# A change to a kernel

A Trainium2 kernel in raw Bass. Each change is traced through the code before it is run; then its result is given, and at the end why.

## The inputs

From the reference program:

~~~python
D_MODEL = 1024
BATCH = 1
SEQ = 1024
DEPTH = 1
GDN_HEADS = 4
GDN_HEAD_DIM = 128
GDN_WIDTH = GDN_HEADS * GDN_HEAD_DIM
GDN_CONV = 4
GDN_CHUNK = 64
DIL_HEADS = 8
DIL_HEAD_DIM = 64
DIL_WIDTH = DIL_HEADS * DIL_HEAD_DIM
DIL_PATTERNS = ((128, 1), (512, 4), (2048, 16))
BAND_BLOCK = 128
MIX_WIDTH = GDN_WIDTH + DIL_WIDTH
IN_COLS = 3 * GDN_WIDTH + GDN_WIDTH + 2 * GDN_HEADS + 3 * DIL_WIDTH
D_FF = 2816
FFN_CONV = 3
EPS = 1e-6
D_MIX = D_MODEL
D_A = D_MIX // 2
D_B = D_MIX - D_A
CHUNK = 128
H_A = 4
HD_A = D_A // H_A
H_B = 4
HD_B = D_B // H_B
CONV_W = 31
D_FF_2 = 4 * D_MODEL
IN_COLS_2 = 2 * D_A + 2 * D_B
_drawn_inputs = setup_inputs
def setup_inputs(seed=0):
    out = dict(first_inputs(seed))
    for name, value in second_inputs(seed + 1).items():
        if name != "x":
            out[name + "_2"] = value
    return out
def setup_inputs(seed=0):
    import zlib
    import numpy as np
    out = dict(_drawn_inputs(seed))
    spreads = {}
    factors = {'norm1_w': 3.159,
     'gdn_norm_w': 5.619,
     'norm2_w': 3.696,
     'sgu_ln_g_2': 4.012,
     'sgu_ln_b_2': 8.0,
     'conv_b_2': 3.793,
     'conv_ln_g_2': 2.751,
     'conv_ln_b_2': 7.267}
    for name, (base, spread) in spreads.items():
        noise = np.random.default_rng([zlib.crc32(name.encode()), seed]).standard_normal(out[name].shape)
        drawn = base * np.exp(spread * noise) if base else spread * noise
        out[name] = __import__('jax').numpy.asarray(drawn.astype(out[name].dtype))
    for name, factor in factors.items():
        out[name] = (out[name] * factor).astype(out[name].dtype)
    return out
~~~

## The kernel

This version passes the check below. Parts that the changes do not touch are left out, as marked.

~~~python
from contextlib import ExitStack
import numpy as np
import concourse.bass as bass
from concourse import mybir
F32 = mybir.dt.float32
F32R = mybir.dt.float32r
ACT = mybir.ActivationFunctionType
ALU = mybir.AluOpType
AX_X = mybir.AxisListType.X
P = 128
D = 1024
S = 1024
KT = D // P
TT = S // P
HALF = 512
EPS = 1e-6
GH = 4
# ... lines 18 to 20 left out
LEVELS = 7
# ... lines 22 to 24 left out
U_QKVB, U_QKV, U_Z, U_OUT1 = 0, 12, 24, 28
# ... lines 26 to 31 left out
T_EQ, T_IK, T_BP, T_G, T_NGC, T_NGAM, T_GE, T_KE, T_N = 0, 4, 8, 12, 16, 20, 24, 28, 32
# ... lines 33 to 60 left out
        self.tile, self.bank, self.act = {}, {}, {}
        self.singles, self.groups, self.shared = [], [], []
        self.at, self.matmul_us, self.vector_us = U_OUT1, 0.0, 0.0
# ... lines 64 to 264 left out
class Mixers:
    TILES = (4, 7, 0, 3), (5, 6, 1, 2)
# ... lines 267 to 378 left out
        engine = {name: e for e, names in self.ON.items() for name in names}
        after = {stage: [] for stage in self.needs}
# ... lines 381 to 396 left out
        self.at = {}
# ... lines 398 to 419 left out
    def in_order(self, after, missing):
        done, todo = [], [stage for stage, n in missing.items() if not n]
        while todo:
            stage = todo.pop()
            done.append(stage)
            for w in after[stage]:
                missing[w] -= 1
                if not missing[w]:
                    todo.append(w)
        return done
def program(nc, a, out):
    ctx = ExitStack()
    with ctx:
        def dram(name, shape):
            return nc.dram_tensor(name, shape, F32, kind="Internal").ap()
        x_s, qkvz_s, qkvb_s = dram("x_s", [P, KT, S]), dram("qkvz_s", [P, 16, S]), dram("qkvb_s", [P, 12, S])
        wl_s = dram("wl_s", [P, 3 * FF1, D])
        def sb(name, shape, dt=F32, where=ctx):
            return where.enter_context(nc.sbuf_tensor(name, shape, dt))
        def sem(name):
            return ctx.enter_context(nc.semaphore(name))
        PS = ctx.enter_context(nc.psum_tensor("PS", [P, 8, HALF], F32))
# ... lines 442 to 448 left out
        ident = sb("ident", [P, P])
# ... lines 450 to 452 left out
        bah, bal, baw = sb("bah", [P, 8, 8], F32R), sb("bal", [P, 8, 8], F32R), sb("baw", [P, 8, 8])
        tab = sb("tab", [P, TT, T_N])
        raw = sb("raw", [P, 2, D])
# ... lines 456 to 475 stand in the diff
            pack = sb("pack", [P, 4, P], where=z)
        with ExitStack() as z:
            st = sb("st", [P, 4, S], where=z)
            cacc = sb("cacc", [P, 2, S], where=z)
            sqb = sb("sqb", [P, S], where=z)
            tmpt = cacc[:, 0, 0:HALF].rearrange("p (a b) -> p a b", b=64)
        with ExitStack() as z:
            sb("before_sqt", [P, 11, S], where=z)
            sqt = sb("sqt", [P, 2, S], where=z)
            diag = sb("diag", [P, TT, P], where=z)
            hf = sb("hf", [P, 2, S], where=z)
        with ExitStack() as z:
            fh, fl = sb("fh", [P, 3, HALF], F32R, where=z), sb("fl", [P, 3, HALF], F32R, where=z)
            ubuf = sb("ubuf", [P, HALF + 2], where=z)
            tail = sb("tail", [P, 2 * FF1, 2], where=z)
            gc, uc = sb("gc", [P, HALF], where=z), sb("uc", [P, HALF], where=z)
            nacc, sq = sb("nacc", [P, HALF], where=z), sb("sq", [P, HALF], where=z)
            rinv = sb("rinv", [P, HALF], where=z)
            hn = sb("hn", [P, 2, HALF], where=z)
            cg = sb("cg", [P, 6, HALF + 30], where=z)
            vg, vt = sb("vg", [P, GH, HALF], where=z), sb("vt", [P, 4, HALF], where=z)
            sgwt, bias = sb("sgwt", [P, GH, P], where=z), sb("bias", [P, GH, P], where=z)
            sgb, cs = sb("sgb", [P, HALF], where=z), sb("cs", [P, HALF], where=z)
# ... lines 499 to 504 left out
        def span(a):
            return slice(a * HALF, a * HALF + HALF)
# ... lines 507 to 537 left out
            return sum(1 for m in sent if m < k and m % 4 == k % 4)
        def final_bank(a, t):
            return 6 if a == 0 else (6, 0, 2, 4)[t]
        names = """const_loaded rows_loaded pack_loaded par_mm par_ready consts_set xt_mm x_written x_spilled w_hi w_lo
# ... lines 542 to 548 stand in the diff
            h_x h_hi h_lo v_gelu v_turned v_copied v_neg v_ssq v_n m_mm m_b g_sig g_ready c_tap c_sum
            c_cen c_sq c_n c_silu u_gelu u_mul fin_mm fin_evac
            sg_mm gate_set halo sgu_loaded final_loaded""".split()
        s = {n: sem(n) for n in names}
        w_loaded = [sem(f"w_loaded{i}") for i in range(2)]
        st_free = [sem(f"st_free{i}") for i in range(4)]
        ch_loaded = [sem(f"ch_loaded{i}") for i in range(2)]
        pair_loaded = [sem(f"pair_loaded{i}") for i in range(2)]
        out_moved = [sem(f"out_moved{i}") for i in range(4)]
        tile_moved = [sem(f"tile_moved{i}") for i in range(4)]
        def end_phase(eng, n):
            eng.drain().then_inc(s["phase_end"], 1)
            eng.wait_ge(s["phase_end"], 5 * n)
        w_in, w_out, w_up, w_down = a["w_in"][0], a["w_out"][0], a["w_up"][0], a["w_down"][0]
        w_in2, w_out2, w_ff1, w_ff2 = a["w_in_2"][0], a["w_out_2"][0], a["w_ff1_2"][0], a["w_ff2_2"][0]
        def cols(w, c):
            return w.rearrange("(k p) n -> p k n", p=P)[:, :, bass.ds(c, P)]
# ... lines 566 to 570 left out
        def soft(j):
            return sm[:] if j % 2 == 0 else raw[:]
# ... lines 573 to 579 left out
        def _(sp):
            def load(k, src, m=0, i=0, down=False):
                if k >= 2:
                    sp.wait_ge(s["w_lo"], k - 1 + m * i)
                dst = raw[:, k % 2] if down else raw[:, k % 2].rearrange("p (k n) -> p k n", k=KT)
                sp.dma_start(dst, src).then_inc(w_loaded[k % 2], 16)
            for i in range(4):
                sp.dma_start(xin[:, 2 * i:2 * i + 2], a["x"][0].rearrange("(t p) d -> p t d", p=P)[:, 2 * i:2 * i + 2])\
                    .then_inc(tile_moved[i], 16)
            for dst, src in ((ident, a["c_ident"]), (triu, a["c_triu"])):
                sp.dma_start(dst[:], src).then_inc(s["const_loaded"], 16)
            n = 0
            for name, lo in (("norm1_w", C_N1), ("norm2_w", C_N2), ("final_norm_w", C_NF), ("norm1_g_2", C_M1),
                             ("norm2_g_2", C_M2), ("final_g_2", C_MF)):
                v = a[name] if len(a[name].shape) == 1 else a[name][0]
                sp.dma_start(pack[lo:lo + 8, 0], v.rearrange("(r p) -> r p", p=P)).then_inc(s["pack_loaded"], 16)
            sp.dma_start(pack[C_CONV:C_CONV + 48, 0],
                         a["conv_qkv_w"][0].rearrange("a (r p) -> (a r) p", p=P)).then_inc(s["pack_loaded"], 16)
            for name, lo in (("conv_b_2", C_CB), ("conv_ln_g_2", C_LG), ("conv_ln_b_2", C_LB),
                             ("sgu_ln_g_2", C_SG), ("sgu_ln_b_2", C_SB)):
                sp.dma_start(pack[lo:lo + 4, 0], a[name][0].rearrange("(r p) -> r p", p=P)).then_inc(s["pack_loaded"], 16)
            sp.dma_start(pack[C_GN:C_GN + 1, 0], a["gdn_norm_w"]).then_inc(s["pack_loaded"], 16)
            ff = a["ffn_conv_w"][0].rearrange("a (r p) -> (a r) p", p=P)
            sp.dma_start(pack[0:88, 1], ff[0:88, :]).then_inc(s["pack_loaded"], 16)
            sp.dma_start(pack[0:44, 2], ff[88:132, :]).then_inc(s["pack_loaded"], 16)
            sp.dma_start(pack[0:124, 3], a["conv_w_2"][0].rearrange("a (r p) -> (a r) p", p=P)).then_inc(s["pack_loaded"], 16)
            for dst, src in ((small[:, 0:4], a["dt_bias"][0]), (small[:, 4:8], a["a_log"][0])):
                sp.dma_start(dst, src.partition_broadcast(P)).then_inc(s["rows_loaded"], 16)
            sp.dma_start(baw[:], w_in.rearrange("(k p) n -> p k n", p=P)[:, :, 2048:2056]).then_inc(s["ba_loaded"], 16)
            for n in range(12):
                load(U_QKVB + n, cols(w_in, 2056 + P * n))
# ... lines 611 to 621 stand in the diff
                sp.dma_start(ch[:, c % 2], qkvz_s[:, :, c * P:(c + 1) * P]).then_inc(ch_loaded[c % 2], 16)
# ... lines 623 to 641 stand in the diff
                        .then_inc(tile_moved[2 * a_ + m], 16)
                if a_ == 0:
                    for n in range(2, 4):
                        load(U_OUT1 + n, cols(w_out, P * n))
            sp.dma_start(blocks(vt[:, 0]), a["sgu_w_2"][0].rearrange("h t s -> t h s")).then_inc(s["sgu_loaded"], 16)
            sp.dma_start(blocks(vt[:, 1]), a["sgu_b_2"][0].partition_broadcast(P)).then_inc(s["sgu_loaded"], 16)
            def load(k, src, down=False):
                if k - 2 in kept:
                    sp.wait_ge(s["w_hi"], k - 1)
                else:
                    sp.wait_ge(s["w_lo"], dense.split_before(k - 1))
                dst = raw[:, k % 2] if down else raw[:, k % 2].rearrange("p (k n) -> p k n", k=KT)
                sp.dma_start(dst, src).then_inc(w_loaded[k % 2], 16)
                back(k - 1)
            def back(k):
                if k in kept:
                    sp.wait_ge(s["w_used"], k - 3)
                    if sent_before(k):
                        sp.wait_ge(st_free[k % 4], 112 + 16 * sent_before(k))
                    sp.dma_start(wl[:, k % 4].bitcast(F32), wl_s[:, kept[k]]).then_inc(tile_moved[k % 4], 16)
            for stage in dense.order:
                if stage[0] == "out":
                    k, n = unit_of[stage], stage[3]
                    if k >= U_OUT1 + 4:
                        load(k, cols(w_out if stage[1] == 1 else w_out2, n * P))
                elif stage[0] == "gate":
                    load(unit_of[stage], cols(w_up, stage[2] * P))
                elif stage[0] == "up":
                    load(unit_of[stage], cols(w_up, (FF1 + stage[2]) * P))
                elif stage[0] == "ffn2":
                    load(unit_of[stage], cols(w_ff1, stage[2] * P))
                elif stage[0] == "u":
                    load(unit_of[stage], cols(w_in2, stage[2] * P))
                elif stage[0] == "v":
                    load(unit_of[stage], cols(w_in2, (GH + stage[2]) * P))
                elif stage[0] == "val":
                    load(unit_of[stage], cols(w_in2, (2 * GH + stage[2]) * P))
                elif stage[0] == "sig":
                    load(unit_of[stage], cols(w_in2, (3 * GH + stage[2]) * P))
                elif stage[0] == "group" and stage[4] == 0:
                    k, p = unit_of[("down",) + stage[1:4]], stage[3]
                    for m in range(2):
                        load(k + m, rows(w_down if stage[1] == 1 else w_ff2, (2 * p + m) * P), down=True)
            back(U_DENSE - 1)
            for b in range(4):
                sp.wait_ge(out_moved[b], 32)
        @block.gpsimd
        def _(pool):
# ... lines 690 to 693 left out
            nc.gpsimd.memset(ones[:], 1.0).then_inc(s["consts_set"], 1)
            pool.wait_ge(s["const_loaded"], 32)
            pool.wait_ge(s["x_written"], KT)
            pool.dma_start(x_s, x[:]).then_inc(s["x_spilled"], 16)
            norm_halves(0)
            for n in range(12):
                pool.wait_ge(s["st_written"], n + 1)
                pool.dma_start(qkvb_s[:, n], st[:, n % 4]).then_inc(st_free[n % 4], 16)
            with pool.Fori(0, 3) as i:
# ... lines 703 to 708 stand in the diff
            for b in range(4):
# ... lines 710 to 718 stand in the diff
                if stage[0] == "prep" and stage[1] in sent:
                    k = stage[1]
                    pool.wait_ge(s["w_lo"], dense.split_before(k + 1))
                    pool.dma_start(wl_s[:, sent[k]], wl[:, k % 4].bitcast(F32)).then_inc(st_free[k % 4], 16)
                elif stage == ("clow", 0, 3):
                    pool.wait_ge(s["h_lo"], count("h_lo", *stage))
                    nc.gpsimd.tensor_copy(cg[:, 2:6, 0:30], cg[:, 2:6, HALF:HALF + 30]).then_inc(s["halo"], 1)
# ... lines 726 to 729 left out
                elif stage[0] == "fturn":
                    a_, t = stage[1:]
                    pool.wait_ge(s["fin_evac"], count("fin_evac", *stage))
                    at = a_ * HALF + t * P
                    pool.dma_start(out[0, at:at + P, :], out_tile(t)).then_inc(out_moved[t], 16)
        @block.scalar
        def _(act):
# ... lines 737 to 769 left out
            for n in range(12):
                prep(n + 2, (n + 2) % 4)
                act.wait_ge(s["w_used"], n + 1)
                if n >= 4:
                    act.wait_ge(st_free[n % 4], 16 * (n // 4))
                A(st[:, n % 4], acc(n % 2), ACT.Copy, scale=(0.125 if n < 4 else 1.0)).then_inc(s["st_written"], 1)
            act.wait_ge(s["st_written"], 12)
            A(sqb[:], st[:, 3], ACT.Square).then_inc(s["sq_init"], 1)
            with act.Fori(0, 3) as i:
                for u in range(4):
                    prep(U_QKV + u + 2, (u + 2) % 4, 4, i)
                    act.wait_ge(s["w_used"], U_QKV + u + 1 + 4 * i)
# ... lines 782 to 784 left out
                    act.wait_ge(st_free[u], 48 + 16 * i)
# ... lines 786 to 788 left out
                    A(sqb[:], st[:, u], ACT.Square).then_inc(s["st_written"], 1)
            act.wait_ge(s["ba_mm"], 1)
            A(cacc[0:8, 1, :], acc(2)[0:8], ACT.Copy).then_inc(s["ba_copied"], 1)
            for n in range(4):
                prep(U_Z + n + 2, (n + 2) % 4)
                act.wait_ge(s["w_used"], U_Z + n + 1)
                act.wait_ge(st_free[n], 96)
                A(st[:, n], acc(n % 2), ACT.Silu).then_inc(s["st_written"], 1)
# ... lines 797 to 801 left out
                    A(tmpt[:, 3, 0:32], tmpt[:, 2, 0:32], ACT.Sigmoid).then_inc(s["tab_act"], 1)
                    A(tmpt[:, 5, 0:32], tmpt[:, 4, 32:64], ACT.Exp, scale=-1.0).then_inc(s["tab_act"], 1)
                    A(small[:, 24:28], small[:, 4:8], ACT.Exp).then_inc(s["tab_act"], 1)
# ... lines 805 to 811 stand in the diff
                if name == "gam":
                    act.wait_ge(s["d_ready"], c + 1)
                    if c:
                        act.wait_ge(s["qd_ready"], c)
                    A(G["gam"][:], heads(1), ACT.Exp).then_inc(s["gam_ready"], 1)
                elif name == "E":
                    act.wait_ge(s["d_ready"], c + 1)
                    A(G["E"][:], G["E"][:], ACT.Exp).then_inc(s["e_ready"], 1)
                elif name == "half":
                    act.wait_ge(s["lev_t"], 6 * c + 6)
                    if c:
                        act.wait_ge(s["u_mm"], c)
                    else:
                        act.wait_ge(s["consts_set"], 2)
                    for r in range(2):
                        q = slice(64 * r, 64 * r + 64)
                        last = A(G["TTf"][q, :, q], G["TTT"][q, 1], ACT.Copy)
                    last.then_inc(s["tf_ready"], 1)
                elif name == "cp6":
                    act.wait_ge(s["lev_w"], 7 * c + 7)
                    if c:
                        act.wait_ge(s["u_mm"], c)
                    A(G["TTf"][0:64, :, 64:128], corner[0:64], ACT.Copy).then_inc(s["tx_ready"], 1)
                elif name == "ke":
                    act.wait_ge(s["kT_mm"], c + 1)
                    if c:
                        act.wait_ge(s["su_mm"], c)
                    for h in range(GH):
                        last = A(G["ke"][:, h], heads(2)[:, h], ACT.Copy, scale=tab[:, c, T_KE + h:T_KE + h + 1])
                    last.then_inc(s["ke_ready"], 1)
                elif name == "uc":
                    act.wait_ge(s["u_mm"], c + 1)
                    if c:
                        act.wait_ge(s["o_mm"], c)
                        act.wait_ge(s["su_mm"], c)
                    A(G["u"][:], heads(0), ACT.Copy).then_inc(s["u_ready"], 1)
                elif name == "sq":
                    act.wait_ge(s["o_mm"], c + 1)
# ... lines 850 to 852 left out
                    for h in range(GH):
                        A(junk[:, h], heads(2)[:, h], ACT.Square, accum_out=oc[:, 0, h:h + 1]).then_inc(s["o_sq"], 1)
                elif name == "osd":
                    act.wait_ge(s["o_v"], c + 1)
                    A(oc[:, 2], oc[:, 1], ACT.Sqrt).then_inc(s["o_sd"], 1)
                elif name == "oh":
                    act.wait_ge(s["og_ready"], c + 1)
                    A(hh[:, 0:GH, c * P:(c + 1) * P], G["og"][:], ACT.Copy).then_inc(s["oh_ready"], 1)
                elif name == "vb":
# ... lines 862 to 864 left out
                    A(vb[:, i % 2].rearrange("p t d -> p (t d)"), PS[:, 3:5, :].rearrange("p a b -> p (a b)"), ACT.Copy)\
                        .then_inc(s["vb_ready"], 1)
                elif name == "exp":
# ... lines 868 to 870 left out
                    A(soft(j)[:, e, 0:n], soft(j)[:, e, 0:n], ACT.Exp, bias=ac[:, 1, 2 * j + e:2 * j + e + 1],
                      accum_out=ac[:, 2, 2 * j + e:2 * j + e + 1]).then_inc(s["s_exp"], 1)
                elif name == "pt":
                    j, m, e = stage[2:]
                    lo, hi, _ = mixers.keys(c, j, m)
# ... lines 876 to 879 left out
                    A(pt[:, e, 0:hi - lo], PS[:, 5 + e, 0:hi - lo], ACT.Copy).then_inc(s["p_evac"], 1)
                elif name == "bhi":
                    j = stage[2]
# ... lines 883 to 889 stand in the diff
                bank = PS[:, bank_of[stage][0], :]
                act.wait_ge(s["w_used"], unit_of[stage] + 1)
                if done_before:
                    act.wait_ge(s["f_two"], done_before)
                A(ubuf[:, 2:HALF + 2], bank, ACT.Copy)
                if a_ == 0:
                    A(tail[:, J, :], bank[:, HALF - 2:HALF], ACT.Copy)
# ... lines 897 to 905 left out
            for stage in dense.order:
# ... lines 907 to 1014 left out
                elif name == "cmean":
# ... lines 1016 to 1020 left out
                    A(cs[:], cg[:, q, 0:HALF], ACT.Square).then_inc(s["c_sq"], 1)
# ... lines 1022 to 1036 left out
        def _(dve):
# ... lines 1038 to 1054 left out
            def norm_inverse(r):
                if r:
                    dve.wait_ge(s["n_cols"], r)
                else:
                    dve.wait_ge(s["n_sq"], TT)
# ... lines 1060 to 1062 left out
            def norm_diagonal(r):
                norm_inverse(r)
                TTo(diag[:], again(ident[:], TT), first(small[:, 24:32], P), ALU.mult).then_inc(s["n_diag"], 1)
# ... lines 1066 to 1143 left out
            done(STT(tab[:, :, T_G:T_G + 4], pl.rearrange("p (t c) -> p t c", c=4), -1.0,
                     again(small[:, 24:28], TT), ALU.mult, ALU.mult))
            dve.sem_inc(s["tab_dve"], 1)
            prep(U_Z + 3, 3)
            for n in range(2):
                prep(U_OUT1 + n, n)
            dve.wait_ge(s["tab_mm"], 1)
            ge, ke, ngam, ngc = (tab[:, :, n:n + 4] for n in (T_GE, T_KE, T_NGAM, T_NGC))
            done(TS(ngc, PS[:, 5, 0:32].rearrange("p (t c) -> p t c", c=4), -1.0, None, ALU.mult))
            done(V_.tensor_copy(ge, PS[:, 5, 32:64].rearrange("p (t c) -> p t c", c=4)))
            TTo(ke, ge, ngc, ALU.add).then_inc(s["tab_dve"], 1)
# ... lines 1155 to 1161 stand in the diff
                for h in range(GH):
                    last = STT(out[:, h], in0[:, h], tab[:, c, col + h:col + h + 1], in1(h), op0, op1)
                return last
            for stage in mixers.order["dve"]:
                name, c = stage[:2]
                p, i = c % 2, c // 2
                if name == "D":
                    dve.wait_ge(s["gc_mm"], c + 1)
                    if c:
                        dve.wait_ge(s["at_ready"], c)
                    by_head(G["E"], heads(1), T_NGC, c, lambda h: neg[:], ALU.add, ALU.add).then_inc(s["d_ready"], 1)
                elif name == "LT":
# ... lines 1174 to 1177 left out
                    by_head(G["LT"], heads(1), T_BP, c, lambda h: G["E"][:, h], ALU.mult, ALU.mult).then_inc(s["lt_ready"], 1)
                elif name == "U":
# ... lines 1180 to 1183 left out
                    if l < 6:
                        TTo(G["U"][:], corner, again(lmask[:, l], GH), ALU.mult).then_inc(s["lev_u"], 1)
                    else:
                        TS(G["U"][64:128], corner[64:128], -1.0, None, ALU.mult).then_inc(s["lev_u"], 1)
                elif name == "T":
                    l = stage[2]
                    dve.wait_ge(s["lev_w"], 7 * c + l + 1)
                    if l:
                        dve.wait_ge(s["lev_t"], 6 * c + l)
                        TTo(G["TTT"][:], G["TTT"][:], inverse, ALU.add).then_inc(s["lev_t"], 1)
# ... lines 1194 to 1199 left out
                elif name == "AT":
                    dve.wait_ge(s["e_ready"], c + 1)
                    dve.wait_ge(s["qk_mm"], c + 1)
                    if c:
                        dve.wait_ge(s["o_mm"], c)
                    by_head(G["AT"], heads(2), T_BP, c, lambda h: G["E"][:, h], ALU.mult, ALU.mult).then_inc(s["at_ready"], 1)
                elif name == "v":
                    dve.wait_ge(s["vT_mm"], c + 1)
                    if c:
                        dve.wait_ge(s["u_mm"], c)
                    TTo(G["v"][:], heads(2), first(tab[:, c, T_IK:T_IK + 4], P), ALU.mult).then_inc(s["v_ready"], 1)
                elif name == "qd":
                    dve.wait_ge(s["gam_ready"], c + 1)
                    dve.wait_ge(ch_loaded[p], 16 * (i + 1))
                    if c:
                        dve.wait_ge(s["o_mm"], c)
                    TTo(G["qd"][:], ch[:, p, 0:4], G["gam"][:], ALU.mult).then_inc(s["qd_ready"], 1)
                elif name == "r":
                    dve.wait_ge(s["ks_mm"], c + 1)
                    dve.wait_ge(s["v_ready"], c + 1)
                    by_head(G["v"], heads(2), T_NGAM, c, lambda h: G["v"][:, h], ALU.mult, ALU.add).then_inc(s["r_ready"], 1)
                elif name == "St":
                    dve.wait_ge(s["o_mm"], c + 1)
                    dve.wait_ge(s["su_mm"], c + 1)
                    dve.wait_ge(s["s_ready"], c + 1)
                    by_head(G["St"], G["St"], T_GE, c, lambda h: heads(0)[:, h], ALU.mult, ALU.add).then_inc(s["s_ready"], 1)
                elif name == "ov":
                    dve.wait_ge(s["o_sq"], GH * c + GH)
                    STT(oc[:, 1], oc[:, 0], 1.0 / P, tab[:, c, T_EQ:T_EQ + 4], ALU.mult, ALU.add).then_inc(s["o_v"], 1)
                elif name == "orec":
# ... lines 1230 to 1232 left out
                    V_.reciprocal(oc[:, 3], oc[:, 2]).then_inc(s["o_r"], 1)
                elif name == "on":
                    dve.wait_ge(s["o_r"], c + 1)
                    if c:
                        dve.wait_ge(s["ot_mm"], c)
# ... lines 1238 to 1243 stand in the diff
                    STT(G["og"][:], heads(2), par[:, C_GN:C_GN + 1], ch[:, p, 12:16], ALU.mult, ALU.mult)\
                        .then_inc(s["og_ready"], 1)
                elif name == "lo":
                    dve.wait_ge(s["oh_ready"], c + 1)
                    TTo(hl[:, 0:GH, c * P:(c + 1) * P], G["og"][:], hh[:, 0:GH, c * P:(c + 1) * P].bitcast(F32),
                        ALU.subtract).then_inc(s["ol_ready"], 1)
                elif name == "ttr":
# ... lines 1251 to 1256 stand in the diff
                        dve.wait_ge(s["p_mm"], step(c - 1, j + 2, 0) + 1)
                    k = 4 * j + 2 * m + e
                    V_.memset(small[:, 254 + e:255 + e], 0.0)
                    V_.tensor_tensor_reduce(out=soft(j)[:, e, lo:hi], in0=PS[:, 3 + e, 0:hi - lo],
                                            in1=strip[:, S - n + lo:S - n + hi], scale=1.0, scalar=-3e38, op0=ALU.add,
                                            op1=ALU.max, accum_out=ac[:, 0, k:k + 1]).then_inc(s["s_max"], 1)
                elif name == "mx":
                    j = stage[2]
                    dve.wait_ge(s["s_max"], 2 * step(c, j, mixers.last_of(j)) + 2)
                    top = ac[:, 0, 4 * j:4 * j + 2]
                    if mixers.last_of(j):
                        done(TTo(top, top, ac[:, 0, 4 * j + 2:4 * j + 4], ALU.max))
                    TS(ac[:, 1, 2 * j:2 * j + 2], top, -1.0, None, ALU.mult).then_inc(s["s_neg"], 1)
                elif name == "dg":
                    j = stage[2]
                    dve.wait_ge(s["s_exp"], 8 * c + 2 * j + 2)
                    done(V_.reciprocal(ac[:, 3, 2 * j:2 * j + 2], ac[:, 2, 2 * j:2 * j + 2]))
# ... lines 1274 to 1277 left out
                    for e in range(2):
                        last = TS(dgt[:, j % 2, e], ident[:], ac[:, 3, 2 * j + e:2 * j + e + 1], None, ALU.mult)
                    last.then_inc(s["dg_ready"], 1)
                elif name == "blo":
                    j = stage[2]
                    at = mixers.TILES[p][j] * P
# ... lines 1284 to 1290 stand in the diff
                TS(dst, PS[:, bank, 0:4], over, EPS, ALU.mult, ALU.add).then_inc(s[signal], 1)
            downs = 0
            for stage in dense.order:
                name, a_ = stage[0], (stage[1] if len(stage) > 1 else None)
                bank = bank_of[stage][0] if stage in bank_of else None
                if name == "prep":
                    if sent_before(a_):
                        dve.wait_ge(st_free[a_ % 4], 112 + 16 * sent_before(a_))
# ... lines 1299 to 1313 left out
                elif name in ("gate", "up"):
# ... lines 1315 to 1317 left out
                    STT(dst[:], ubuf[:, 1:HALF + 1], column(C_FF01 + 2 * FF1 + J), dst[:], ALU.mult, ALU.add)\
                        .then_inc(s["f_one"], 1)
                elif name == "two":
# ... lines 1321 to 1323 left out
                    STT(dst[:], ubuf[:, 0:HALF], column(C_FF01 + J), dst[:], ALU.mult, ALU.add).then_inc(s["f_two"], 1)
# ... lines 1325 to 1342 left out
                elif name == "diag":
                    dve.wait_ge(s["q_sd"], count("q_sd", "cols", a_))
                    done(V_.reciprocal(small[:, 24:28], small[:, 16:20]))
                    TTo(blocks(sums(a_)), again(ident[:], 4), first(small[:, 24:28], P), ALU.mult).then_inc(s["q_diag"], 1)
# ... lines 1347 to 1372 left out
                elif name == "mean":
                    dve.wait_ge(s["v_copied"], count("v_copied", "turn", a_, 3))
                    TS(small[:, 40:44], small[:, 32:36], -1.0 / HALF, None, ALU.mult).then_inc(s["v_neg"], 1)
                elif name == "var":
                    dve.wait_ge(s["v_ssq"], count("v_ssq", "dev", a_, 3))
                    TS(small[:, 56:60], small[:, 48:52], 1.0 / HALF, EPS, ALU.mult, ALU.add).then_inc(s["q_v"], 1)
# ... lines 1379 to 1400 left out
                elif name == "val":
# ... lines 1402 to 1405 left out
                    TTo(cg[:, 2 + q, 30:30 + HALF], PS[:, bank, :], sgb[:], ALU.mult).then_inc(s["g_ready"], 1)
                elif name == "tap":
                    q, i = stage[2:]
                    c, w = cg[:, q, 0:HALF], column(C_C31 + 4 * i + q)
                    if i == TAPS31 - 1:
# ... lines 1411 to 1413 left out
                        TS(c, cg[:, 2 + q, i:i + HALF], w, column(C_CB + q), ALU.mult, ALU.add).then_inc(s["c_tap"], 1)
                    else:
                        dve.wait_ge(s["c_tap"], count("c_tap", "tap", a_, q, i + 1))
                        STT(c, cg[:, 2 + q, i:i + HALF], w, c, ALU.mult, ALU.add).then_inc(s["c_tap"], 1)
# ... lines 1418 to 1424 left out
                elif name == "cdiag":
                    dve.wait_ge(s["q_sd"], count("q_sd", "cvar", *stage[1:]))
                    done(V_.reciprocal(small[:, 112:116], small[:, 104:108]))
                    TTo(blocks(cs[:]), again(ident[:], 4), first(small[:, 112:116], P), ALU.mult).then_inc(s["q_diag"], 1)
# ... lines 1429 to 1452 left out
        def _(pe):
            mm, tr = nc.tensor.matmul, nc.tensor.transpose
            def unit(k, slot, bank, m=0, i=0, stats=None, mixed_last=False):
                pe.wait_ge(s["w_lo"], k + 1 + m * i)
                order = [4, 5, 6, 7, 0, 1, 2, 3] if mixed_last else list(range(KT))
                for kk in order:
                    if mixed_last and kk == 0:
                        pe.wait_ge(s["m_lo"], TT)
# ... lines 1461 to 1517 left out
            pe.wait_ge(s["consts_set"], 1)
# ... lines 1519 to 1521 left out
            for n in range(12):
                if n >= 2:
                    pe.wait_ge(s["st_written"], n - 1)
                unit(n, n % 4, n % 2, stats=0 if n == 0 else None)
            pe.wait_ge(s["sq_init"], 1)
            with pe.Fori(0, 3) as i:
                for u in range(4):
                    pe.wait_ge(s["st_written"], 11 + 4 * i + u)
                    unit(U_QKV + u, u, u % 2, 4, i)
                    pe.wait_ge(s["st_written"], 12 + 4 * i + u)
                    for tt in range(TT):
                        last = mm(PS[:, 7, bass.ds(tt * 12 + 4 * i + u, 1)], sqb[:, tt * P:(tt + 1) * P], ones[:, 0:1],
# ... lines 1534 to 1536 left out
            for kk in range(KT):
                for n, (w, h) in enumerate(((bah, hh), (bah, hl), (bal, hh))):
                    for q in range(2):
                        last = mm(PS[0:8, 4 + q, :], w[:, kk, :], h[:, kk, q * HALF:(q + 1) * HALF],
                                  start=kk == 0 and n == 0, stop=kk == KT - 1 and n == 2)
            last.then_inc(s["ba_mm"], 1)
            for n in range(4):
                pe.wait_ge(s["st_written"], U_Z + n - 1)
                unit(U_Z + n, n, n % 2)
                if n == 0:
                    pe.wait_ge(s["ba_copied"], 1)
                    for t in range(TT):
                        last = tr(PS[:, 6, 8 * t:8 * t + 8], cacc[0:8, 1, t * P:(t + 1) * P], ident[0:8, 0:8])
                    last.then_inc(s["ba_mm"], 1)
                elif n == 2:
# ... lines 1552 to 1558 stand in the diff
                return last
            def turn_tiles(bank, src):
                for h in range(GH):
                    last = tr(heads(bank)[:, h], src[:, h], ident[:])
                return last
            def both(dst, left, right):
                for h in range(GH):
                    for r in range(2):
                        q = slice(64 * r, 64 * r + 64)
                        last = mm(dst(q, h), left(q, h), right(q, h), start=True, stop=True)
                return last
            def unity(q, h):
                return ident[q, q]
            for stage in mixers.order["pe"]:
                name, c = stage[:2]
                p, i = c % 2, c // 2
                q_, k_, v_ = ch[:, p, 0:4], ch[:, p, 4:8], ch[:, p, 8:12]
# ... lines 1576 to 1581 stand in the diff
                elif name == "kk":
                    pe.wait_ge(s["gam_ready"], c + 1)
                    pe.wait_ge(ch_loaded[p], 16 * (i + 1))
                    four(1, k_, k_).then_inc(s["kk_mm"], 1)
                elif name == "cor" and stage[2] < 6:
                    l = stage[2]
                    if l == 0:
                        pe.wait_ge(s["lt_ready"], c + 1)
                        pe.wait_ge(s["s_ready"], c + 1)
# ... lines 1591 to 1593 left out
                    both(lambda q, h: corner[q, h], lambda q, h: G["LT"][q, h, q],
                         (lambda q, h: G["TTT"][q, 0, h]) if l else unity).then_inc(s["lev_l"], 1)
                elif name == "cor":
                    pe.wait_ge(s["lev_t"], 6 * c + 6)
                    pe.wait_ge(s["lev_u"], 7 * c + 6)
                    for h in range(GH):
                        last = mm(corner[64:128, h], G["LT"][0:64, h, 64:128], G["TTT"][0:64, 0, h], start=True, stop=True)
                    last.then_inc(s["lev_l"], 1)
                elif name == "join" and stage[2] < 6:
# ... lines 1603 to 1608 left out
                    back = (lambda q, h: G["TTT"][q, 1, h]) if l else unity
                    both(lambda q, h: inverse[q, 0, h], back, lambda q, h: G["U"][q, h])
                    both(lambda q, h: inverse[q, 1, h], lambda q, h: G["U"][q, h], back).then_inc(s["lev_w"], 1)
                elif name == "join":
                    pe.wait_ge(s["lev_u"], 7 * c + 7)
                    for h in range(GH):
                        last = mm(corner[0:64, h], G["U"][64:128, h], G["TTT"][64:128, 1, h], start=True, stop=True)
                    last.then_inc(s["lev_w"], 1)
# ... lines 1617 to 1622 stand in the diff
                    pe.wait_ge(s["at_ready"], c + 1)
                    turn_tiles(2, k_).then_inc(s["kT_mm"], 1)
                elif name == "vT":
                    pe.wait_ge(s["ke_ready"], c + 1)
                    turn_tiles(2, v_).then_inc(s["vT_mm"], 1)
                elif name == "kS":
                    pe.wait_ge(s["v_ready"], c + 1)
                    pe.wait_ge(s["s_ready"], c + 1)
                    four(2, k_, G["St"]).then_inc(s["ks_mm"], 1)
                elif name == "u":
                    pe.wait_ge(s["r_ready"], c + 1)
                    pe.wait_ge(s["tf_ready"], c + 1)
                    pe.wait_ge(s["tx_ready"], c + 1)
                    four(0, G["TTf"], G["v"]).then_inc(s["u_mm"], 1)
                elif name == "o":
                    pe.wait_ge(s["r_ready"], c + 1)
                    pe.wait_ge(s["u_ready"], c + 1)
                    pe.wait_ge(s["qd_ready"], c + 1)
                    pe.wait_ge(s["at_ready"], c + 1)
                    for h in range(GH):
                        mm(heads(2)[:, h], G["qd"][:, h], G["St"][:, h], start=True, stop=False)
                        last = mm(heads(2)[:, h], G["AT"][:, h], G["u"][:, h], start=False, stop=True)
                    last.then_inc(s["o_mm"], 1)
                elif name == "SU":
                    pe.wait_ge(s["u_ready"], c + 1)
                    pe.wait_ge(s["ke_ready"], c + 1)
                    four(0, G["ke"], G["u"]).then_inc(s["su_mm"], 1)
                elif name == "ot":
                    pe.wait_ge(s["on_ready"], c + 1)
                    turn_tiles(2, G["on"]).then_inc(s["ot_mm"], 1)
                elif name == "vt":
# ... lines 1654 to 1661 stand in the diff
                    lo, hi, _ = mixers.keys(c, j, m)
                    at, k = mixers.TILES[p][j] * P, step(c, j, m)
                    if k:
                        pe.wait_ge(s["s_max"], 2 * k)
                    if p == 0 and (j, m) == (0, 0):
# ... lines 1667 to 1673 stand in the diff
                    j, m = stage[2:]
                    lo, hi, _ = mixers.keys(c, j, m)
                    k = step(c, j, m)
                    pe.wait_ge(s["dg_ready"], 4 * c + j + 1)
                    if k:
                        pe.wait_ge(s["p_evac"], 2 * k)
                    for e in range(2):
                        for b in range(lo, hi, P):
                            last = mm(PS[:, 5 + e, b - lo:b - lo + P], soft(j)[:, e, b:b + P], dgt[:, j % 2, e], start=True, stop=True)
                    last.then_inc(s["p_mm"], 1)
                elif name == "pv":
                    j, m = stage[2:]
                    lo, hi, n = mixers.keys(c, j, m)
                    pe.wait_ge(s["p_evac"], 2 * (step(c, j, m) + 1))
                    if m == 0 and 4 * c + j:
                        pe.wait_ge(s["b_lo"], 4 * c + j)
                    for b in range(lo, hi, P):
                        for e in range(2):
# ... lines 1692 to 1698 stand in the diff
                    pe.wait_ge(s[FREES[before[0]]], count(FREES[before[0]], *before))
            def weights_ready(k):
                if k in kept:
                    pe.wait_ge(s["w_hi"], k + 1)
# ... lines 1703 to 1716 left out
            def half_unit(stage, a_):
# ... lines 1718 to 1720 left out
                for kk in range(KT):
# ... lines 1722 to 1724 left out
                    mm(bank, wh[:, k % 4, cut], hh[:, kk, span(a_)], start=kk == 0, stop=False)
                    mm(bank, wh[:, k % 4, cut], hl[:, kk, span(a_)], start=False, stop=False)
                    last = mm(bank, wl[:, k % 4, cut], hh[:, kk, span(a_)], start=False, stop=kk == KT - 1)
# ... lines 1728 to 1751 left out
            def over_partitions(src, stage, signal):
                free(stage)
                mm(PS[:, bank_of[stage][0], :], ones[:], src, start=True, stop=True).then_inc(s[signal], 1)
            for stage in dense.order:
# ... lines 1756 to 1801 left out
                elif name == "fturn":
                    t, at = stage[2], a_ * HALF + stage[2] * P
# ... lines 1804 to 1813 left out
def shape_constants():
    at = np.arange(P)
# ... lines 1816 to 1834 left out
~~~

## The check

Each version is built for the chip and then run in the instruction-level simulator with its race detector on. The run must end, and the outputs must be finite and agree with the reference within bounds. A version can fail by a data race, a semaphore race, a deadlock, NaN or inf, wrong values, a read of memory that it has not written, or a refusal by the build. The simulator fills memory that was never written with NaN and refuses most reads of bytes that still belong to an earlier tile.

## Change 1, to the kernel above

~~~diff
--- before.py
+++ after.py
@@ -456,20 +456,22 @@
         wh, wl = sb("wh", [P, 4, D], F32R), sb("wl", [P, 4, D], F32R)
         hh, hl = sb("hh", [P, KT, S], F32R), sb("hl", [P, KT, S], F32R)
         with ExitStack() as z:
-            strip, lmask = sb("strip", [P, S], where=z), sb("lmask", [P, LEVELS - 1, 64], where=z)
+            ch = sb("ch", [P, 2, 16, P], where=z)
+            qkvb = [sb("qkvb0", [P, 3, S], where=z)]
+            lmask = sb("lmask", [P, LEVELS - 1, 64], where=z)
             neg, identc = sb("neg", [P, P], where=z), sb("identc", [P, 64], where=z)
-            ch = sb("ch", [P, 2, 16, P], where=z)
-            qkvb = sb("qkvb", [P, 2, 3, S], where=z)
-            vb = sb("vb", [P, 2, TT, P], where=z)
-            G = {n: sb(n, [P, GH, P], where=z) for n in "E gam LT AT v ke qd u St on og TTf".split()}
+            oc = sb("oc", [P, 4, GH], where=z)
+            ac = sb("ac", [P, 4, 16], where=z)
+            sm = sb("sm", [P, 2, S], where=z)
+            qkvb.append(sb("qkvb1", [P, 3, S], where=z))
+            pt = sb("pt", [P, 2, HALF], where=z)
+            junk = sb("junk", [P, GH, P], where=z)
+            G = {n: sb(n, [P, GH, P], where=z) for n in "on og v u E gam LT AT ke qd St TTf".split()}
             G["TTT"] = sb("TTT", [P, 2, GH, 64], where=z)
             G["U"] = sb("U", [P, GH, 64], where=z)
-            junk = sb("junk", [P, GH, P], where=z)
-            oc = sb("oc", [P, 4, GH], where=z)
-            sm = sb("sm", [P, 2, S], where=z)
-            pt = sb("pt", [P, 2, HALF], where=z)
+            strip = sb("strip", [P, S], where=z)
+            vb = sb("vb", [P, 2, TT, P], where=z)
             dgt = sb("dgt", [P, 2, 2, P], where=z)
-            ac = sb("ac", [P, 4, 16], where=z)
         x = sb("x", [P, KT, S])
         with ExitStack() as z:
             xin = sb("xin", [P, TT, D], where=z)
@@ -542,7 +544,7 @@
             w_used n_sq n_v n_sd n_diag n_R n_x n_hi n_lo n_lo_odd v_chain tap0 conv silu sq_init
             col_mm ba_loaded ba_hi ba_lo ba_mm ba_copied st_written phase_end tab_dve tab_act tab_mm tables_loaded
             gc_mm d_ready gam_ready e_ready kk_mm lt_ready i_ready lev_l lev_u lev_w lev_t tf_ready tx_ready
-            qk_mm at_ready kT_mm ke_ready vT_mm v_ready qd_ready ks_mm r_ready u_mm u_ready o_mm su_mm s_ready
+            z_loaded qk_mm at_ready kT_mm ke_ready vT_mm v_ready qd_ready ks_mm r_ready u_mm u_ready o_mm su_mm s_ready
             o_sq o_v o_sd o_r on_ready ot_mm og_ready oh_ready ol_ready
             vt_mm vb_ready s_mm s_max s_neg s_exp dg_ready p_mm p_evac pv_mm b_hi b_lo
             x_done u_evac f_one f_two f_silu a_f a_hi a_lo r_relu d_mm q_sq q_acc q_cols q_v q_sd q_diag q_spread q_R
@@ -611,11 +613,6 @@
             with sp.Fori(0, 3) as i:
                 for u in range(4):
                     load(U_QKV + u, cols(w_in, (4 * i + u) * P), 4, i)
-            for n in range(4):
-                load(U_Z + n, cols(w_in, 1536 + P * n))
-            for n in range(2):
-                load(U_OUT1 + n, cols(w_out, P * n))
-            end_phase(sp, 1)
             def chunk(c):
                 if c >= 2:
                     sp.wait_ge(s["og_ready"], c - 1)
@@ -623,19 +620,35 @@
             def pair(i):
                 if i >= 2:
                     sp.wait_ge(s["s_mm"], 12 * (i - 1))
-                sp.dma_start(qkvb[:, i % 2], qkvb_s.rearrange("p (m t) s -> p m t s", m=3)[:, :, i, :]).then_inc(pair_loaded[i % 2], 16)
-            chunk(0)
+                sp.dma_start(qkvb[i % 2][:], qkvb_s.rearrange("p (m t) s -> p m t s", m=3)[:, :, i, :]).then_inc(pair_loaded[i % 2], 16)
+            for n in range(2):
+                load(U_Z + n, cols(w_in, 1536 + P * n))
+            sp.wait_ge(s["x_spilled"], 16)
+            sp.wait_ge(s["st_written"], U_QKV + 1)
+            for b in range(4):
+                sp.wait_ge(st_free[b], 48)
             sp.dma_start(neg[:], a["c_after"]).then_inc(s["tables_loaded"], 16)
-            pair(0)
             sp.dma_start(strip[:], a["c_strip"]).then_inc(s["tables_loaded"], 16)
             sp.dma_start(lmask[:], a["c_levels"]).then_inc(s["tables_loaded"], 16)
-            chunk(1)
+            pair(0)
+            for n in range(2, 4):
+                load(U_Z + n, cols(w_in, 1536 + P * n))
+            for b in range(4):
+                sp.wait_ge(st_free[b], 96)
+            for c in range(2):
+                sp.dma_start(ch[:, c, 0:12], qkvz_s[:, 0:12, c * P:(c + 1) * P]).then_inc(ch_loaded[c], 16)
+            for n in range(2):
+                load(U_OUT1 + n, cols(w_out, P * n))
+            for b in range(4):
+                sp.wait_ge(st_free[b], 112)
             pair(1)
+            for c in range(2):
+                sp.dma_start(ch[:, c, 12:16], qkvz_s[:, 12:16, c * P:(c + 1) * P]).then_inc(s["z_loaded"], 16)
             for c in range(2, TT):
                 chunk(c)
                 if c in (3, 5):
                     pair((c + 1) // 2)
-            end_phase(sp, 2)
+            end_phase(sp, 1)
             for a_ in range(2):
                 for m in range(2):
                     sp.dma_start(x[:, 4 * m:4 * m + 4, span(a_)], x_s[:, 4 * m:4 * m + 4, span(a_)])\
@@ -703,6 +716,8 @@
                 for u in range(4):
                     pool.wait_ge(s["st_written"], 13 + u + 4 * i)
                     pool.dma_start(qkvz_s[:, bass.ds(4 * i + u, 1), :], st[:, u:u + 1]).then_inc(st_free[u], 16)
+            nc.gpsimd.memset(G["TTf"][:], 0.0).then_inc(s["consts_set"], 1)
+            nc.gpsimd.memset(G["St"][:], 0.0).then_inc(s["s_ready"], 1)
             for n in range(4):
                 pool.wait_ge(s["st_written"], U_Z + n + 1)
                 pool.dma_start(qkvz_s[:, 12 + n], st[:, n]).then_inc(st_free[n], 16)
@@ -710,9 +725,6 @@
                 pool.wait_ge(st_free[b], 16 * 7)
             pool.wait_ge(s["x_spilled"], 16)
             end_phase(pool, 1)
-            nc.gpsimd.memset(G["TTf"][:], 0.0).then_inc(s["consts_set"], 1)
-            nc.gpsimd.memset(G["St"][:], 0.0).then_inc(s["s_ready"], 1)
-            end_phase(pool, 2)
             nc.gpsimd.memset(ubuf[:, 0:2], 0.0).then_inc(s["halo"], 1)
             nc.gpsimd.memset(cg[:, 2:6, 0:30], 0.0).then_inc(s["halo"], 1)
             for stage in dense.order:
@@ -805,7 +817,6 @@
             act.wait_ge(s["tab_dve"], 4)
             for dst, src, sign in ((T_NGAM, T_NGC, -1.0), (T_GE, T_GE, 1.0), (T_KE, T_KE, 1.0)):
                 A(tab[:, :, dst:dst + 4], tab[:, :, src:src + 4], ACT.Exp, scale=sign).then_inc(s["tab_act"], 1)
-            end_phase(act, 1)
             for stage in mixers.order["act"]:
                 name, c = stage[:2]
                 p, i = c % 2, c // 2
@@ -883,7 +894,7 @@
                     at = mixers.TILES[p][j] * P
                     act.wait_ge(s["pv_mm"], step(c, j, mixers.last_of(j)) + 1)
                     A(hh[:, GH + i, at:at + P], PS[:, 7, 0:P], ACT.Copy).then_inc(s["b_hi"], 1)
-            end_phase(act, 2)
+            end_phase(act, 1)
             def evacuate(stage, dst, col, free, done_before):
                 name, a_, j = stage
                 J = j if name == "gate" else FF1 + j
@@ -1155,7 +1166,6 @@
             dve.wait_ge(s["tab_act"], 7)
             done(TS(ngam, ngam, -1.0, None, ALU.mult))
             done(TTo(ke, ke, tab[:, :, T_BP:T_BP + 4], ALU.mult))
-            end_phase(dve, 1)
             TTo(identc[:], ident[:, 0:64], ident[:, 64:128], ALU.add).then_inc(s["i_ready"], 1)
             dve.wait_ge(s["tables_loaded"], 48)
             def by_head(out, in0, col, c, in1, op0, op1):
@@ -1238,6 +1248,8 @@
                     TTo(G["on"][:], heads(2), first(oc[:, 3], P), ALU.mult).then_inc(s["on_ready"], 1)
                 elif name == "og":
                     dve.wait_ge(s["ot_mm"], c + 1)
+                    if c < 2:
+                        dve.wait_ge(s["z_loaded"], 32)
                     if c:
                         dve.wait_ge(s["oh_ready"], c)
                         dve.wait_ge(s["ol_ready"], c)
@@ -1251,6 +1263,9 @@
                     j, m, e = stage[2:]
                     lo, hi, n = mixers.keys(c, j, m)
                     dve.wait_ge(s["s_mm"], step(c, j, m) + 1)
+                    if c == 0 and (j, m, e) == (0, 0, 0):
+                        for b in range(4):
+                            dve.wait_ge(st_free[b], 112)
                     if m == 0 and j >= 2:
                         dve.wait_ge(s["p_mm"], step(c, j - 2, 1) + 1)
                     elif m == 0 and c:
@@ -1284,7 +1299,7 @@
                     dve.wait_ge(s["b_hi"], 4 * c + j + 1)
                     TTo(hl[:, GH + i, at:at + P], PS[:, 7, 0:P], hh[:, GH + i, at:at + P].bitcast(F32), ALU.subtract)\
                         .then_inc(s["b_lo"], 1)
-            end_phase(dve, 2)
+            end_phase(dve, 1)
             def half_low(dst, src, high):
                 TTo(dst, src, high.bitcast(F32), ALU.subtract).then_inc(s["h_lo"], 1)
             def root_in(dst, bank, over, signal):
@@ -1552,7 +1567,6 @@
                     pe.wait_ge(s["tab_dve"], 3)
                     mm(PS[:, 5, 0:32], triu[:], tab[:, :, T_G:T_G + 4], start=True, stop=True)
                     mm(PS[:, 5, 32:64], ones[:], tab[:, :, T_G:T_G + 4], start=True, stop=True).then_inc(s["tab_mm"], 1)
-            end_phase(pe, 1)
             def four(bank, left, right):
                 for h in range(GH):
                     last = mm(heads(bank)[:, h], left[:, h], right[:, h], start=True, stop=True)
@@ -1576,6 +1590,8 @@
                 if name == "gc":
                     if c:
                         pe.wait_ge(s["lev_t"], 6 * c)
+                    else:
+                        pe.wait_ge(s["st_written"], U_OUT1)
                     for h in range(GH):
                         last = mm(heads(1)[:, h], tab[:, c, T_G + h:T_G + h + 1].broadcast_to([P, P]), triu[:], start=True, stop=True)
                     last.then_inc(s["gc_mm"], 1)
@@ -1617,6 +1633,8 @@
                 elif name == "qk":
                     if c:
                         pe.wait_ge(s["og_ready"], c)
+                    else:
+                        pe.wait_ge(s["st_written"], U_OUT1)
                     pe.wait_ge(ch_loaded[p], 16 * (i + 1))
                     four(2, k_, q_).then_inc(s["qk_mm"], 1)
                 elif name == "kT":
@@ -1654,8 +1672,10 @@
                     pe.wait_ge(pair_loaded[i % 2], 16 * (i // 2 + 1))
                     if c:
                         pe.wait_ge(s["s_max"], 12 * c)
+                    else:
+                        pe.wait_ge(s["st_written"], U_OUT1)
                     for t in range(TT):
-                        last = tr(PS[:, 3 + t // 4, (t % 4) * P:(t % 4 + 1) * P], qkvb[:, i % 2, 2, t * P:(t + 1) * P], ident[:])
+                        last = tr(PS[:, 3 + t // 4, (t % 4) * P:(t % 4 + 1) * P], qkvb[i % 2][:, 2, t * P:(t + 1) * P], ident[:])
                     last.then_inc(s["vt_mm"], 1)
                 elif name == "sc":
                     j, m = stage[2:]
@@ -1667,7 +1687,7 @@
                         pe.wait_ge(s["vb_ready"], i + 1)
                     for e in range(2):
                         rows_ = slice(64 * e, 64 * e + 64)
-                        last = mm(PS[:, 3 + e, 0:hi - lo], qkvb[rows_, i % 2, 0, at:at + P], qkvb[rows_, i % 2, 1, lo:hi],
+                        last = mm(PS[:, 3 + e, 0:hi - lo], qkvb[i % 2][rows_, 0, at:at + P], qkvb[i % 2][rows_, 1, lo:hi],
                                   start=True, stop=True)
                     last.then_inc(s["s_mm"], 1)
                 elif name == "tr":
@@ -1692,7 +1712,7 @@
                             ch_ = slice(64 * e, 64 * e + 64)
                             last = mm(PS[ch_, 7, 0:P], vb[:, i % 2, b // P, ch_], pt[:, e, b - lo:b - lo + P], start=b == 0, stop=b + P == n)
                     last.then_inc(s["pv_mm"], 1)
-            end_phase(pe, 2)
+            end_phase(pe, 1)
             def free(stage, at=1):
                 before = bank_of[stage][at]
                 if before is not None:
~~~

### Trace

1. Hunks in order.
 - Mixer scope: re-laid out; `qkvb` is split into two tensors.
 - Semaphores: `z_loaded` is added.
 - SP: `end_phase` goes; the weight, table, `ch` and pair loads interleave behind `x_spilled`, `st_written` and `st_free`; `ch` for c<2 loads as 0:12 and 12:16.
 - Pool: the `TTf` and `St` memsets move ahead of the z spills.
 - ACT, DVE, PE: one phase end goes and the other is renumbered 1.
 - DVE: `og` waits `z_loaded`; the first `ttr` waits `st_free` 112.
 - PE: `gc`, `qk` and `vt` at c=0 wait `st_written` 28.

2. Layout in bytes per partition, from the scope base.
 - New mixer scope: `ch` 0–16384, `qkvb0` –28672, `lmask` –30208, `neg` –30720, `identc` –30976, `oc` –31040, `ac` –31296, `sm` –39488, `qkvb1` –51776, `pt` –55872, `junk` –57920, `on` –59968, `og` –62016, `v`/`u` –66112, eight more G tiles `E`…`TTf` –82496 (`St` 78400–80448), `TTT`/`U` –85568, `strip` –89664, `vb` –97856, `dgt` –99904.
 - Old scopes: `x` 0–32768, `st` 32768–49152, `cacc` –57344, `sqb` –61440. In the norm scope `sqt` is 77824–86016, `diag` –90112, `hf` –98304. The set of buffers is unchanged, so space does not grow.

3. SP waits. `U_QKV + 1` is 13, not 25, so `st_written` 13 means the first qkv unit was evacuated. Each unit adds one (12, then 12, then 4 make 28). Could SP deadlock with ACT, which preps two units ahead? Units 24 and 25 are loaded before the new waits. ACT's qkv loop preps up to unit 25, so it finishes and `st_free` reaches 96. Units 26 and 27 are loaded before the 96 wait; z0 and z1 prep exactly those. Unit 28 waits `w_lo` 27 and unit 29 waits `w_lo` 28, as before. After them z2 and z3 run and the pool spills bring 112. No cycle appears.

4. Spill counts. Each slot gets three qkvb spills (48), three qkv (96) and one z (112). ACT waits `st_free` before rewriting a slot, so one DMA per slot semaphore is in flight. `pair(0)` after 48, `ch` 0:12 after 96 and 12:16 after 112 therefore read landed DRAM data. The Trainium skill's DMA page says only the full increment means landed; these waits use full multiples.

5. Tables, `pair(0)` and `ch` over `x`. The spill is closed by `sp.wait_ge(s["x_spilled"], 16)`. The normalization reads of `x` produce `hh`/`hl`, which PE consumed entirely for unit 0, before `st_written` 13. `strip` lies over `sqt` and `diag`, equally finished.

6. `identc` lies inside `x` (row 7), and DVE writes it before waiting `tables_loaded`. Can the spill still be reading? DVE has done `prep(U_Z + 3, 3)`. Unit 27's load is issued by SP only after its `x_spilled` wait, and the prep consumes that load. The order is transitive and closes.

7. `pair(1)` writes 39488–51776, over st1–st3 and over `tmpt` (49152–51200). `st_free` 112 covers `st`. For `tmpt`, does the table arithmetic end first? `load(U_OUT1 + 1)` precedes `pair(1)` and waits `w_lo` 28, which unit 27's prep gives. DVE runs `prep(U_Z + 3, 3)` after `done(STT(tab[:, :, T_G:T_G + 4], pl…`; that STT waits on the ACT table steps. Later table work printed uses PSUM and `tab`, not `tmpt`. Here the order holds.

8. `sm` covers the end of `x`, st0 and part of st1. Its first writer is `ttr`, with the added loop `dve.wait_ge(st_free[b], 112)`. The `x` part is covered through `tables_loaded`, which SP starts after `x_spilled`. Odd j writes `raw`: `ttr` waits `s_mm`, whose first matmul waits `vb_ready`, and ACT reaches `vb` after prepping unit 29.

9. Remaining overlays.
 - `pt` and `junk` over `cacc`/`sqb` are written after `p_mm` and `o_mm`, behind PE's older reads. `cacc` transposes and `sqb` matmuls are earlier in PE's in-order completion.
 - `on` and `og` follow the same chain.
 - `vb` and `dgt` over `diag`/`hf` come after PE work that needed the finished norm.
 - v through U touch only `xin`, `pack` or `sqt` bytes, all dead.

10. Pool memsets. They run after `st_written` 24, so `sqt` under `St` and `TTf` is dead. `consts_set` reaches 2 for ACT's `half`; `s_ready` starts at 1 for PE and DVE. Neither depends on a later phase.

11. PSUM. Do mixer writes hit banks the projections still use? `gc` (bank 1), `qk` (bank 2) and `vt` (banks 3, 4) wait for 28, so every z evacuation is done; `ba_copied` was waited for earlier. Bank 5 is read by DVE for `ngc` and `ge`; PE's `tr` waits `dg_ready`, later on DVE. Bank 6 has the same guard, and bank 7 is written after `p_evac`. The definitions of `acc`, `corner` and `inverse` are left out; the first uses of `corner` and `inverse` follow `lt_ready`, hence `gc` and the 28.

12. Values once guarded by the barrier. `gc` reads `T_G`, for which PE already waited `tab_dve` 3. ACT's `gam` waits `d_ready`, its `ke` waits `kT_mm` behind `at_ready`: DVE's table edits precede both. `oh` and `bhi` overwrite `hh`, but only after PE results later than all projection units.

13. Split `ch`. `ch_loaded[c]` still gains 16 for c<2, and chunk 2 brings 32 for i=1. Only `og` reads 12:16; `z_loaded` 32 waits for both DMAs. Chunk 2 waits `og_ready` 1, which follows both z loads.

14. Phase ends: five engines, one call each before dense, wait 5. Lines left out could hold another call, but none is printed. `qkvb[i % 2][rows_, 0, at:at + P]` gives the same 64 by 128 view as before; the memsets are SBUF only.

15. No fault found. The riskiest access is `pair(1)` over `tmpt`, closed by unit 29's load waiting `w_lo` 28; next is `identc` over `x`, closed by the weight loads behind `x_spilled`. The forecast is a pass, with residual risk in the unprinted helpers.

Verdict before the run: it passes the check (chance of passing: 83 in 100).

### Result

The version passed the check. It also gave the right result on a Trainium2 chip.

## Why change 1 passed

A near version failed with a data race:

~~~text
PsumBankConflict: PSUM bank conflict (core 0): PE WRITE(PS) and the earlier Activation READ(PS) both use PSUM bank 1, partitions 0-31, and nothing orders them: the earlier instruction is Activation instruction #104 and engine PE is only synchronized with Activation instructions through #102.
Prior Instruction I-1567 : ACT Activation wait:S[st_free2]>=96 out=[dt.float32@st_set+2048:[[4096, 128], [1, 1024]]] in=[dt.float32@PS_set:[[4096, 128], [1, 1024]], 0, 1, 0] func=ActivationFunctionType.Silu  update:S[st_written]++1
[cut]
~~~

From that version to this one:

~~~diff
--- before.py
+++ after.py
@@ -1591,4 +1591,6 @@
                     if c:
                         pe.wait_ge(s["lev_t"], 6 * c)
+                    else:
+                        pe.wait_ge(s["st_written"], U_OUT1)
                     for h in range(GH):
                         last = mm(heads(1)[:, h], tab[:, c, T_G + h:T_G + h + 1].broadcast_to([P, P]), triu[:], start=True, stop=True)
~~~

With the phase end between the z loop and the mixers gone (the `end_phase(pe, 1)` that remains stands after the mixers), nothing but semaphores separates the last projection evacuations from the first mixer matmuls. In the printed z loop PE's last such wait is `pe.wait_ge(s["st_written"], U_Z + n - 1)` at n=3, which is 26. That covers z0 and z1 only; z2 brings 27 and z3 brings 28. The first `gc` writes `heads(1)`, bank 1.

The near version lacked the c=0 wait there. Its message names a PE WRITE of bank 1 against an ACT Silu that reads 1024 columns from PS offset 0, that is banks 0 and 1. The Silu waits `st_free2>=96`, so it is z2, `A(st[:, n], acc(n % 2), ACT.Silu)` at n=2.

The `else: pe.wait_ge(s["st_written"], U_OUT1)` waits for 28, so z2 and z3 have both been read. ACT increments on completion and runs its queue in order. The `qk` and `vt` branches carry the same wait for their first writes.

The rule that nothing may leave such a pair unordered comes from the message. The Trainium skill's PSUM page agrees: two engines on one bank and quadrant at once raise `PSUM_COLLISION`, so the bank must be guarded by semaphore.

The trace in hindsight. The forecast was right. Step 11 decided it: it tied `gc` in bank 1, `qk` in bank 2 and `vt` in banks 3 and 4 to the count of 28. It did not count that PE otherwise held only 26, which is what makes the `gc` wait necessary. Step 15 ranked `pair(1)` over `tmpt` as riskiest; the near run shows that the bank 1 handover depends on the added `gc` wait. No run shown takes the order of `pair(1)` away.

The byte offsets, the 112 per slot and the `w_lo` counts recount correctly.

Steps 7, 11 and 14 leaned partly on left-out lines: the table arithmetic, `acc`, `corner` and `inverse`, and a possible further phase end. The pass raises no fault in any of them, and the chip run gave the right result.

To carry over. When an all-engine phase barrier is removed, count for the first PSUM write of the next phase which evacuations its engine has really waited for, bank by bank, including the last two double-buffered units.
